# A change to a kernel

A Trainium2 kernel in Tile. Each change is traced through the code before it is run; then its result is given, and at the end why.

## The inputs

From the reference program:

~~~python
D_MODEL = 1024
BATCH = 1
SEQ = 512
DEPTH = 2
HEAD_DIM = 64
ATTN_HEADS = 8
ATTN_KV_HEADS = 2
ATTN_GROUP = ATTN_HEADS // ATTN_KV_HEADS
WINDOW = 128
ATTN_BLOCK = 128
ROPE_THETA = 10000.0
RET_HEADS = 4
RET_DK = 64
RET_DV = 64
RET_CHUNK = 128
GLA_HEADS = 4
GLA_DK = 32
GLA_DV = 64
GLA_CHUNK = 64
GLA_GATE_RANK = 16
GLA_GATE_NORMALIZER = 16.0
EPS = 1e-6
ATTN_W = ATTN_HEADS * HEAD_DIM
RET_W = RET_HEADS * RET_DV
GLA_W = GLA_HEADS * GLA_DV
D_MIX = ATTN_W + RET_W + GLA_W
IN_SIZES = (
    ATTN_HEADS * HEAD_DIM, ATTN_KV_HEADS * HEAD_DIM, ATTN_KV_HEADS * HEAD_DIM, ATTN_W,
    RET_HEADS * RET_DK, RET_HEADS * RET_DK, RET_HEADS * RET_DV, RET_W,
    GLA_HEADS * GLA_DK, GLA_HEADS * GLA_DK, GLA_HEADS * GLA_DV, GLA_W,
    GLA_GATE_RANK,
)
D_IN = sum(IN_SIZES)
IN_SPLITS = [int(s) for s in np.cumsum(IN_SIZES)[:-1]]
GRID_W = 64
CTX_LEN = 256
Q_BLOCK = 128
NEG_INF = -1e30
A_Q_HEADS = 8
A_KV_HEADS = 2
A_GROUP = A_Q_HEADS // A_KV_HEADS
B_HEADS = 8
def setup_inputs(seed=0):
    out = dict(first_inputs(seed))
    for name, value in second_inputs(seed + 1).items():
        if name != "x":
            out[name + "_2"] = value
    return out
def setup_inputs(seed=0):
    import zlib
    import numpy as np
    out = dict(_drawn_inputs(seed))
    spreads = {}
    factors = {'b_mod': 2.86,
     'pre_norm_gain': 3.553,
     'post_norm_gain': 6.371,
     'attn_sinks': 8.0,
     'gla_gate_b': 8.0,
     'gla_norm_gain': 8.0,
     'ev_sink_2': 8.0,
     'ev_q_norm_2': 6.237,
     'od_qk_norm_2': 8.0,
     'od_lambda_2': 8.0,
     'od_subln_2': 2.746}
    for name, (base, spread) in spreads.items():
        noise = np.random.default_rng([zlib.crc32(name.encode()), seed]).standard_normal(out[name].shape)
        drawn = base * np.exp(spread * noise) if base else spread * noise
        out[name] = __import__('jax').numpy.asarray(drawn.astype(out[name].dtype))
    for name, factor in factors.items():
        out[name] = (out[name] * factor).astype(out[name].dtype)
    return out
~~~

## The kernel

This version passes the check below. Parts that the changes do not touch are left out, as marked.

~~~python
import math
from contextlib import ExitStack, contextmanager
from functools import partial
import numpy as np
import concourse.bass as bass
import concourse.tile as tile
from concourse import mybir
from concourse._compat import with_exitstack
F32 = mybir.dt.float32
F32R = mybir.dt.float32r
BF16 = mybir.dt.bfloat16
I32 = mybir.dt.int32
# ... lines 13 to 22 left out
CL = 256
NCT = CL // 128
TK = S + CL
# ... lines 26 to 68 left out
def _units(w, idx):
    k = w.shape[0] // 128
# ... lines 71 to 80 left out
def _xt(x):
    return x.reshape(x.shape[-2], KD, 128).transpose(2, 1, 0)
# ... lines 83 to 91 left out
def _consts():
    c = {}
    c["ident"] = np.eye(128, dtype=np.float32)
# ... lines 95 to 132 left out
    ph = np.repeat([math.pi / 2, 0.0], 64).astype(np.float32)
    c["freq"] = np.c_[f, ph].astype(np.float32)
    rows = np.repeat(np.arange(S // 64), 64)
# ... lines 136 to 147 left out
    sel = np.zeros((128, 2), np.float32)
    for g in range(4):
        for v in range(2):
            sel[32 * g + v, v] = 0.5
    c["mod_sel"] = sel
# ... lines 153 to 155 left out
class Net:
    def __init__(self, ctx, tc, I, out):
        self.tc, self.nc, self.I, self.out = tc, tc.nc, I, out
# ... lines 159 to 161 left out
        self.ps = p("psum", space=PSUM)
# ... lines 163 to 167 left out
        self.std = self.rp, self.bank
    def name(self, s):
        self.n += 1
        return f"{s}_{self.n}"
# ... lines 172 to 178 left out
    def tl(self, pool, shape, dt, tag, bufs):
        return pool.tile(shape, dt, tag=tag, bufs=bufs, name=self.name(tag))
    def pg(self, shape, dt=F32):
        return self.tl(self.sb, shape, dt, "pg", 10)
    def rp(self, shape, dt=F32):
        return self.tl(self.sb, shape, dt, "rp", 9)
    def sm(self, shape, dt=F32):
        return self.tl(self.sb, shape, dt, "sm", 24)
    def area(self, pool, name, **bufs):
        return lambda kind, shape, dt=F32: self.tl(pool, shape, dt, name + kind, bufs[kind])
    def bank(self, shape, tag="b"):
        return self.tl(self.ps, shape, F32, tag, 2)
    def flat(self, shape):
        n = math.prod(shape[1:])
        w = self.wide()[:, 0, :n]
        return w.rearrange("p (t n) -> p t n", n=shape[2]) if len(shape) == 3 else w
# ... lines 195 to 200 left out
    def oy(self, T):
        return [self.oy1(T) for _ in range(2)]
    def new_h(self, T, pool=None):
        if T == S:
            return tuple(self.tl(self.sb, [128, KD, T], F32R, t, 1) for t in ("hh", "hl"))
        t = self.tl(self.sb if pool is None else pool, [128, 2, KD, T], F32R, "hh" if pool is None else "hc", 1)
        return t[:, 0], t[:, 1]
    def const(self, name, shape, dt=F32, src=None):
        t = self.cp.tile(shape, dt, tag=name, name=name)
        self.nc.sync.dma_start(t, self.I[name] if src is None else src)
        return t
    def const_r(self, t, shape, name):
        r = self.cp.tile(shape, F32R, tag=name, name=name)
        self.nc.vector.tensor_copy(r, t)
        return r
    def scr(self, shape, name):
        return self.dr.tile(shape, F32, tag=name, name=name)
    def woven(self, *streams, until=False):
        live = [[g, n, 0, a] for g, n, a in streams]
        first, result = live[0], None
        while live:
# ... lines 222 to 226 left out
            except StopIteration as e:
                live.remove(s)
                if s is first:
# ... lines 230 to 242 left out
    def lagged(self, blocks, front=0, back=0):
        last = None
        for b in blocks:
            with self.ahead(front):
                next(b)
            if last is not None:
# ... lines 249 to 260 left out
    def first(self, g, n):
        for _ in range(n):
            next(g)
            yield
    def steps(self, g):
        for _ in g:
            pass
    @contextmanager
    def ahead(self, n):
# ... lines 270 to 277 left out
        for _ in range(used - 1):
            snap()
    def tick(self):
        if self.bg is None:
            return
        self.due += self.rate
        while self.due >= 1 and self.bg is not None:
            self.due -= 1
            with self.kind("mods"):
                if next(self.bg, self) is self:
# ... lines 288 to 290 left out
    def kind(self, name):
        return self.ahead(self.kinds.get(name, 0))
    def drain(self):
        if self.bg is not None:
# ... lines 295 to 309 left out
    def split(self, src, hi, lo, scale=1.0, eng="pool"):
        if scale == 1.0:
            self.nc.scalar.copy(hi, src)
# ... lines 313 to 317 left out
    def weights(self, src, n, where=None):
        nc = self.nc
        raw = self.tl(self.sb, [128, 1024], F32, "wr", 3)
        with self.kind("load"):
# ... lines 322 to 325 left out
        with self.kind("split"):
            nc.scalar.copy(hi[:, :n], raw[:, :n])
# ... lines 328 to 330 left out
    def dense(self, src, h, T, ks=range(KD), tag="d"):
        hi, lo = self.weights(src, len(ks) * 128)
        ps = self.bank([128, T], tag)
# ... lines 334 to 341 left out
    def dense_tok(self, src, h, T, n, per):
        nt = T // 128
        acc = [self.wide() for _ in range(-(-nt // 2))]
        views = [acc[t // 2][:, t % 2, :n] for t in range(nt)]
        for k0 in range(0, KD, per):
            m = min(per, KD - k0)
            hi, lo = self.weights(src[:, k0:k0 + m, :].rearrange("p k c -> p (k c)"), m * n)
            for t in range(nt):
# ... lines 350 to 359 left out
        for (wh, wl), (hh, hl) in zip(w, hs):
# ... lines 361 to 363 left out
    def rstd_cols(self, sq_tiles, T, groups, width, add=False, al=None):
        nc = self.nc
        nt = T // 128
        groups, add = (self.ones_col, True) if groups is None else (groups, add)
        per = groups.shape[-1]
        n = per if add else per * len(sq_tiles)
        ps = (al or self.std)[1]([128, nt, n])
        m = len(sq_tiles)
        for i, sq in enumerate(sq_tiles):
            for t in range(nt):
                o = ps[:, t, :] if add else ps[:, t, i * per:(i + 1) * per]
                self.mm(o, sq[:, t * 128:t * 128 + 128], groups, i + t == 0, (i, t) == (m - 1, nt - 1))
        ms = self.sm([128, nt, n])
        nc.vector.tensor_scalar(ms, ps, 1.0 / width, EPS, op0=ALU.mult, op1=ALU.add)
        r = self.sm([128, nt, n])
        nc.gpsimd.tensor_tensor(r, ms, self.mhalf[:, None, :].to_broadcast([128, nt, n]), op=ALU.pow)
        return r
    def spread(self, cols, T, reps=None, al=None):
        nt = T // 128
        ps = (al or self.std)[1]([128, T])
        if reps is None:
            src = lambda t: cols[:, t, :].to_broadcast([128, 128])
        else:
            n = 128 // reps
            rep = self.rp([128, nt, n, reps])
            self.nc.vector.tensor_copy(rep, cols[:, :, :, None].to_broadcast([128, nt, n, reps]))
            src = lambda t: rep[:, t].rearrange("p a b -> p (a b)")
        for t in range(nt):
            self.nc.tensor.transpose(ps[:, t * 128:t * 128 + 128], src(t), self.ident)
        return ps
    def square(self, x, T, al=None):
# ... lines 395 to 397 left out
    def square_sums(self, xs, T, al=None):
        out, engine = [], None
        for i, (x, plan) in enumerate(zip(xs, "nnvvvvvv")):
            sq = self.square(x, T, al)
            if plan == "n":
                out.append(sq)
# ... lines 404 to 410 left out
    def rstd(self, sq, T, width=D, al=None):
        r = self.spread(self.rstd_cols(sq, T, None, width, al=al), T, al=al)
        if al is not None:
            return r
        o = (al or self.std)[0]([128, T])
        self.nc.scalar.copy(o, r)
# ... lines 417 to 425 left out
    def prenorm_steps(self, x, T, gain, shift, pool=None, al=None):
        nc = self.nc
        n = x.shape[1]
# ... lines 429 to 434 left out
    def norm_tile(self, h, x, k, T, r, gain, shift, al=None):
# ... lines 436 to 447 left out
    def postnorm_steps(self, x, y, ysq, T, gain, al=None):
# ... lines 449 to 452 left out
    def postnorm_tile(self, x, y, k, T, r, gain, al=None):
# ... lines 454 to 457 left out
    def boundary(self, y, ysq, xsrc, gain, nxt, xdst, early=None):
        nc = self.nc
        with self.phase("x") as ph:
# ... lines 461 to 463 left out
            al = partial(self.tl, ph, dt=F32, tag="bp", bufs=8 if early else 5), self.bank if early else self.flat
            yield
            if y is not None:
                yield from self.postnorm_steps(x, y, ysq, S, gain, al)
            if xdst is not None:
# ... lines 469 to 471 left out
            if nxt is None:
# ... lines 473 to 476 left out
            acc = [self.bank([128, S], "d") for _ in range(2)]
            for _ in range((len(early) - 1) // 2):
# ... lines 479 to 491 left out
    def proj(self, f, ps, y, sq, T, first=True, last=True):
        nc = self.nc
        dst = y[f // 4][:, f % 4, :]
        if first:
            nc.scalar.copy(dst, ps)
        else:
            nc.vector.tensor_add(dst, ps, dst)
        if not last:
            return None
        t = self.square(dst, T)
        if sq is None or f == KD - 1:
# ... lines 503 to 505 left out
    def start(self):
        nc, I = self.nc, self.I
        with self.phase("start") as ph:
# ... lines 509 to 518 left out
            acc = [self.bank([128, S], "d") for _ in range(2)]
            for _ in range(2):
# ... lines 521 to 524 left out
            for c in range(4):
                pieces = []
                for p in range(4):
                    raw = self.tl(ph, [128, 2, 512], F32, "raw", 6)
                    nc.sync.dma_start(raw, I["w_mod_start"][c, :, 2 * p:2 * p + 2, :])
                    pieces.append(raw)
# ... lines 531 to 534 left out
                if c < 3:
                    for u in units[2 * c:2 * c + 2]:
                        src = I["w_in"][0, u].rearrange("p k c -> p (k c)")
                        ws.append(self.weights(src, 1024, (ph, f"u{u}") if u else None))
# ... lines 539 to 550 left out
    def mod_vectors(self, names):
# ... lines 552 to 556 left out
        t = self.sm([128, n, KD])
# ... lines 558 to 563 left out
    def mods_new(self, bias, groups, vecs, name):
        cp = self.common
        outs = [cp.tile([128, n * KD], F32, tag=f"{name}{i}", name=f"{name}{i}") for i, (_, n) in enumerate(vecs)]
        b = cp.tile([128, groups * KD], F32, tag=name + "b", name=name + "b")
        self.nc.sync.dma_start(b, bias)
        key = tuple(v for v, _ in vecs)
# ... lines 570 to 572 left out
    def mod_sum(self, pieces, vecs, order):
        c = self.modc[tuple(v for v, _ in vecs)]
        per, n = pieces[0].shape[1:]
        ps = self.bank([128, n])
# ... lines 577 to 581 left out
    def mod_take(self, ps, pool, bufs):
        t = self.tl(pool, [128, ps.shape[1]], F32, "ms", bufs)
        self.nc.scalar.copy(t, ps)
        return t
    def mod_cols(self, t):
        n = t.shape[1]
        o = self.bank([128, n // 128, 2])
# ... lines 589 to 591 left out
    def mods(self, m, wsrc, groups):
        nc = self.nc
        outs, b, vecs = m
        def finish(t, g, q):
            o = self.mod_cols(t)
            w = slice(g * KD + 2 * q, g * KD + 2 * q + 2)
            for i, (_, n) in enumerate(vecs):
# ... lines 599 to 601 left out
        for g in groups:
            for q in range(4):
                pieces = []
                for p in range(2):
# ... lines 606 to 608 left out
                    pieces.append(raw)
                t = self.mod_take(self.mod_sum(pieces, vecs, (1, 0)), self.mp, 2)
                if last is not None:
# ... lines 612 to 623 left out
    def rope(self, f1, f2, tab, T, scale=1.0):
        nc = self.nc
        out = []
        if tab is None:
            for f in (f1, f2):
                hi, lo = self.rp([128, T], F32R), self.rp([128, T])
                self.split_ps(f(), hi, lo, scale)
                out.append((hi, lo))
# ... lines 632 to 643 left out
        for x in (a, c):
            hi = self.rp([128, T], F32R)
            self.split(x, hi, x, scale, "dve")
            out.append((hi, x))
        return out
    def rope_both(self, x, tab, T):
        nc = self.nc
        hi, m = self.rp([128, T], F32R), self.rp([128, T])
        if tab is None:
            self.split(x, hi, m, 1.0, "dve")
            return hi, m
        cos, sin = tab
        w = self.rp([128, T])
        nc.vector.tensor_tensor(m, x, cos, op=ALU.mult)
        nc.vector.tensor_tensor(w[0:64], x[64:128], sin[64:128], op=ALU.mult)
        nc.vector.tensor_tensor(w[64:128], x[0:64], sin[0:64], op=ALU.mult)
        nc.gpsimd.tensor_sub(m[0:64], m[0:64], w[0:64])
        nc.gpsimd.tensor_add(m[64:128], m[64:128], w[64:128])
        self.split(m, hi, m, 1.0, "dve")
        return hi, m
    def put(self, dst, src):
        self.nc.sync.dma_start(dst, src if src.dtype == F32 else src.bitcast(F32))
    def get(self, dst, src):
        self.nc.sync.dma_start(dst.bitcast(F32), src)
    def q_put(self, scr, pieces, h0, n=4, r=32):
        for xi, parts in enumerate(pieces):
            for hl, t in enumerate(parts):
                o = hl * 2 * r + xi * r
                self.put(scr[o:o + r, h0:h0 + n, :].rearrange("r h t -> h r t"), t)
    def k_put(self, scr, pieces, h0, c0, T, n=4):
        for xi, parts in enumerate(pieces):
            for hl, t in enumerate(parts):
                dst = scr[hl, xi * 32:xi * 32 + 32, h0:h0 + n, c0:c0 + T]
                self.put(dst.rearrange("r h t -> h r t"), t)
    def k_put_both(self, scr, parts, c0, T):
        for hl, t in enumerate(parts):
            for xi in range(2):
                dst = scr[hl, xi * 32:xi * 32 + 32, 0:2, c0:c0 + T]
                self.put(dst.rearrange("r h t -> h r t"), t[xi * 64:xi * 64 + 64])
    def k_get(self, at, scr, h, c0, T):
        out = []
        for hl in range(2):
            t = at("k", [128, T], F32R)
            for d in range(2):
                self.get(t[d * 64:d * 64 + 64], scr[hl, :, h, c0:c0 + T])
            out.append(t)
        return out
    def q_get(self, at, scr, h, T):
        t = at("q", [128, T], F32R)
        self.get(t, scr[:, h, :])
        return t
    def vsplit(self, ps, heads):
        t = self.tl(self.vp, [128, heads, 2, 64], F32R, f"v{heads}", 4)
# ... lines 697 to 703 stand in the diff
        nm = self.sm([128, n])
        sums = self.sm([128, n, 2])
        if packed:
            nc.vector.reduce_max(nm, sp, axis=AX.X, negate=True)
            if sink is not None:
                nc.vector.scalar_tensor_tensor(nm, sink, -1.0, nm, op0=ALU.mult, op1=ALU.min)
        P = []
        for m in range(n):
            s = sp[:, m, :] if packed else sp[m]()
            c = nm[:, m:m + 1]
            if not packed:
                with self.kind("max"):
                    nc.vector.reduce_max(c, s, axis=AX.X, negate=True)
                if sink is not None:
                    nc.vector.scalar_tensor_tensor(c, sink[:, m:m + 1], -1.0, c, op0=ALU.mult, op1=ALU.min)
            p = at("p", [128, s.shape[-1]])
# ... lines 720 to 726 stand in the diff
            nc.vector.tensor_add(r, sums[:, :, 0], sums[:, :, 1])
            nc.vector.reciprocal(r, r)
        else:
            nc.vector.reciprocal(r, sums[:, :, 0])
        return (P, r, sums) if want_sums else (P, r)
    def pv(self, P, kts, vpairs):
        nc = self.nc
        n = len(P) * 128
        o = self.bank([128, n], "d")
        for kt, key in kts:
            pt = self.bank([128, n])
            for m in range(len(P)):
                with self.kind("turn"):
                    nc.tensor.transpose(pt[:, m * 128:m * 128 + 128], P[m][:, kt * 128:kt * 128 + 128], self.ident)
            hl = self.pg([128, n], F32R), self.pg([128, n], F32R)
            self.split_ps(pt, *hl)
            vs = vpairs(key)
# ... lines 744 to 771 stand in the diff
        nc.scalar.activation(t, ps, AF.Tanh, scale=0.5)
        nc.vector.scalar_tensor_tensor(t, t, 1.0, ps, op0=ALU.add, op1=ALU.mult)
        return t
    def headnorm(self, o, gain=None):
        nc = self.nc
        cols = self.rstd_cols([self.square(x, S) for x in o], S, self.blk[:, 0:2], 64)
        for i, x in enumerate(o):
            r = self.spread(cols[:, :, 2 * i:2 * i + 2], S, 64)
            if gain is None:
                nc.vector.tensor_tensor(x, x, r, op=ALU.mult)
            else:
                nc.vector.scalar_tensor_tensor(x, x, gain, r, op0=ALU.mult, op1=ALU.mult)
    def split_o(self, o, T, h, ks=range(KD)):
        for k in ks:
            self.split(o[k // 4][:, k % 4, :], h[0][:, k, :], h[1][:, k, :], 1.0, "dve" if k in [1, 3, 5, 7] else "pool")
        return h
    def out_proj(self, wsrc, h, T, y=None, done=()):
        y, sq = y or self.oy(T), None
        ks = [k for k in range(KD) if k not in done]
        for f in range(KD):
            ps = self.dense(wsrc[f, :, ks[0]:ks[-1] + 1].rearrange("p k c -> p (k c)"), h, T, ks, "db"[f % 2])
            sq = self.proj(f, ps, y, sq, T, not done)
            yield
        return y, sq
    def out_head(self, wsrc, h, T, y, ks):
        for f in range(KD):
            ps = self.dense(wsrc[f, :, ks[0]:ks[-1] + 1].rearrange("p k c -> p (k c)"), h, T, ks, "d")
            self.proj(f, ps, y, None, T, True, False)
            yield
    def result(self, g):
        return self.weave((g, 1, 0))
    def angles(self):
        nc, I = self.nc, self.I
        new = lambda dt=F32: self.pg([128, S], dt)
        pi_ = new(I32)
        nc.sync.dma_start(pi_, I["positions"].to_broadcast([128, S]))
        fr = self.const("freq", [128, 2])
        a = new()
        nc.vector.tensor_copy(a, pi_)
        nc.vector.tensor_scalar(a, a, fr[:, 0:1], None, op0=ALU.mult)
        k, ki = new(), new(I32)
        two_pi = 2 * math.pi
        for unit, bits, parts in ((two_pi * 4096, 7, 5), (two_pi, 8, 4)):
            nc.vector.tensor_scalar(k, a, 1.0 / unit, None, op0=ALU.mult)
# ... lines 816 to 834 left out
    def load_angles(self, tab):
        out = []
        for i, t in enumerate(tab):
            d = self.tl(self.vp, [128, S], F32, f"tab{i}", 1)
            self.nc.sync.dma_start(d, t.rearrange("h r t -> (h r) t"))
            out.append(d)
        return out
    def load_tab(self, src, T, pool):
        out = []
        for i in range(2):
            d = self.tl(pool, [128, T], F32, f"tab{i}", 1)
            self.nc.sync.dma_start(d, src[:, i, :T])
            out.append(d)
        return out
    def gla(self, q, k, gv, ga, l, o, ph):
        nc = self.nc
        gw, gb = self.gw[l], self.gb[l]
        lg = self.bank([128, NT, 128])
# ... lines 853 to 855 left out
        e = self.pg([128, NT, 128])
# ... lines 857 to 872 left out
        tot = self.sm([128, 2])
        fx = self.tl(ph, [128, 2, 128], F32, "fx", 1)
        def factors(p):
# ... lines 876 to 878 left out
            for t in (1, 2, 0, 3):
                ps = self.bank([128, 3, 128])
# ... lines 881 to 891 left out
        def level(zk, zq):
            kh, kl = self.pg([128, N2], F32R), self.pg([128, N2], F32R)
# ... lines 894 to 896 left out
            for h in range(4):
                r = slice(32 * h, 32 * h + 32)
                nc.scalar.copy(qb[0][r, :, h, :], v4(zq[r]))
                self.lo(qb[1][r, :, h, :], v4(zq[r]), qb[0][r, :, h, :], eng="dve" if h in [0, 1, 2, 3] else "pool")
            return kh, kl, qb
        def pair(lv, jk, jq):
            kh, kl, qb = lv
            ps = self.bank([128, 4, 128])
# ... lines 905 to 908 left out
        def prod(parts):
            z = self.pg([128, N2])
# ... lines 911 to 916 left out
        def diagonal(lvl, t0):
            if 0 <= lvl < 7 and lvl % 3 == 0 and t0 == 0:
                fs[0] = factors(lvl // 3)
            m = self.gla_mask[:, lvl, None, :].to_broadcast([128, 4, 128])
# ... lines 921 to 930 left out
        yield from self.lagged(diagonal(lvl, t0) for lvl in (7, 0, 1, 2, 3, 4, 5, 6) for t0 in range(0, NT, HT))
# ... lines 932 to 938 left out
        acc = [self.wide() for _ in range(2)]
        for jt in range(NT):
            for i0 in range(jt - jt % 2, NT, 2):
                its = range(max(i0, jt), i0 + 2)
                n = len(its) * 128
                hl = [self.tl(ph, [128, 4, n], F32R, "A", 2) for _ in range(2)]
# ... lines 945 to 958 left out
        for h in range(4):
            self.halves(acc[h // 2][:, h % 2, :], [(o[h // 2][64 * (h % 2):64 * (h % 2) + 64], lambda a: a)], S)
    def retention(self, at, qscr, kscr, vscr, o):
        nc = self.nc
        accs = []
        def blocks():
            for h in range(4):
                q, k = self.q_get(at, qscr, h, S), self.k_get(at, kscr, h, 0, S)
                dec = at("q", [128, S])
                nc.sync.dma_start(dec, self.I["decay"][:, h])
                v = at("v", [128, NT, 128], F32R)
                self.get(v, vscr[:, :, h, :])
                for jt in range(NT):
                    yield block(h, jt, q, k, dec, v)
        def block(h, jt, q, k, dec, v):
            n = S - jt * 128
            ps = self.bank([128, n])
            c = slice(jt * 128, jt * 128 + 128)
            self.mms(ps, [(kk[:, c], q[:, jt * 128:]) for kk in k])
            p = self.pg([128, n])
            nc.vector.tensor_tensor(p, ps, dec[:, :n], op=ALU.mult)
            hi, lo = self.pg([128, n], F32R), self.pg([128, n], F32R)
            self.split(p, hi, lo)
            yield
            if jt == 0:
                accs.append(self.bank([128, S], "d"))
            acc = accs[-1]
            self.mm(acc[:, jt * 128:], v[:, jt, :], hi, jt == 0, False)
            self.mm(acc[:, jt * 128:], v[:, jt, :], lo, False, jt == NT - 1)
            if jt == NT - 1:
                self.halves(acc, [(o[h // 2][64 * (h % 2):64 * (h % 2) + 64], lambda a: a)], S)
        return self.lagged(blocks(), 0, -50)
    def window1(self, at, qscr, kscr, vscr, sink, o):
        def blocks():
            for g in range(2):
                kh, kl = self.k_get(at, kscr, g, 0, S)
                q = [self.q_get(at, qscr, 4 * g + m, S) for m in range(4)]
                v = at("v", [128, NT, 128], F32R)
                self.get(v, vscr[:, :, g, :])
                for b in range(NT):
                    yield block(g, b, kh, kl, q, v)
        def block(g, b, kh, kl, q, v):
            sp = self.wide().rearrange("p a (c n) -> p (a c) n", c=2)
            k0 = max(b - 1, 0) * 128
            kc = slice(k0, k0 + 256)
            for m in range(4):
                qq = q[m][:, b * 128:b * 128 + 128]
# ... lines 1006 to 1014 stand in the diff
        def fm(i):
            return ready.pop(i) if i in ready else self.dense(I["w_in"][l, i].rearrange("p k c -> p (k c)"), h, S, tag="d")
        ob = self.oy1(S)
        og, orr = [ob[:, 2], ob[:, 3]], [ob[:, 0], ob[:, 1]]
        rq, rk = self.scr([128, 4, S], f"rq{l}"), self.scr([2, 64, 4, S], f"rk{l}")
        aq, ak = self.scr([128, 8, S], f"aq{l}"), self.scr([2, 64, 2, S], f"ak{l}")
        rv, av = self.scr([128, NT, 4, 128], f"rv{l}"), self.scr([128, NT, 2, 128], f"av{l}")
        gates = self.scr([128, KD, S], f"gate{l}")
        def values(v, n, dst):
            hl = self.rp([128, n, 2, 64], F32R)
            src = v.rearrange("p (h d) -> p h d", d=64)
            self.split_ps(src, hl[:, :, 0, :], hl[:, :, 1, :])
            self.put(dst, hl.rearrange("p h a d -> p h (a d)"))
        def project1():
            tab = self.load_angles(self.rtab)
            self.q_put(rq, self.rope(partial(fm, 2), partial(fm, 3), tab, S), 0)
            yield
            self.k_put(rk, self.rope(partial(fm, 4), partial(fm, 5), tab, S), 0, 0, S)
            yield
            for t, v in enumerate(self.dense_tok(I["w_tok_b"][l], h, S, 384, 2)):
                values(v[:, 0:256], 4, rv[:, t])
                values(v[:, 256:384], 2, av[:, t])
            yield
        late = 2
        def project2():
            tab = self.load_angles(self.atab)
            self.k_put_both(ak, self.rope_both(fm(6), tab, S), 0, S)
            yield
            for g in range(2):
                self.q_put(aq, self.rope(partial(fm, 7 + 2 * g), partial(fm, 8 + 2 * g), tab, S, 0.125), 4 * g)
                yield
            yield from gate_units(range(done, 8 - late))
        def gate_units(units):
            for i in units:
                self.put(gates[:, (6, 7, 4, 5, 0, 1, 2, 3)[i], :], self.silu2(fm(11 + i), S))
                yield
        q, k = (self.tl(self.c1, [128, S], F32, "q", 2) for _ in range(2))
        nc.scalar.activation(q, fm(0), AF.Copy, scale=32 ** -0.5)
        yield
        nc.scalar.copy(k, fm(1))
        yield
        p1 = project1()
        done = len(ready)
        self.steps(gate_units(range(done)))
        gv, ga = [], []
        for v in self.dense_tok(I["w_tok_a"][l], h, S, 272, 3):
            gv.append(self.vsplit(v[:, 0:256], 4))
            t = self.sm([128, 16])
            nc.scalar.copy(t, v[:, 256:272])
            ga.append(t)
        if l == 0:
            self.setup1()
        gt = self.bank([16, S])
        for t in range(NT):
            nc.tensor.transpose(gt[:, t * 128:t * 128 + 128], ga[t], self.ident)
        gaT = self.pg([16, S])
        nc.scalar.copy(gaT, gt)
# ... lines 1072 to 1097 left out
    def setup(self):
        nc, I = self.nc, self.I
        self.ident = self.const("ident", [128, 128])
        self.ident_r = self.const_r(self.ident, [128, 128], "ident_r")
# ... lines 1102 to 1112 left out
    def setup1(self):
        nc, I = self.nc, self.I
        self.gla_mask = self.cp.tile([128, 8, 128], U8, name="gla_mask")
        for p in range(2):
            t = self.pg([128, 4, 128])
# ... lines 1118 to 1120 left out
        for p in range(3):
            t = self.pg([128, 3, 128])
            nc.sync.dma_start(t, I["gla_w"][:, 3 * p:3 * p + 3])
            nc.vector.tensor_copy(self.gla_w[:, 3 * p:3 * p + 3], t)
        t = self.pg([128, 2, 256])
# ... lines 1126 to 1128 left out
        self.sink1 = self.const("sink1", [128, 16], src=I["attn_sinks"].to_broadcast([128, 16]))
        self.gla_gain = self.const("gla_gain", [128, 2])
        self.gw, self.gb = [], []
        for l in range(2):
            self.gw.append(self.const(f"gw{l}", [16, 128], src=I["gla_gate_w"][l]))
            self.gb.append(self.const(f"gb{l}", [1, 128], src=I["gla_gate_b"][l:l + 1]))
# ... lines 1135 to 1139 left out
    def setup2(self):
        nc, I = self.nc, self.I
        self.cp = self.common
        t = self.pg([128, 384])
        nc.sync.dma_start(t, I["bmask"])
        self.bmask = self.const_r(t, [128, 384], "bmask_r")
        self.sink2 = self.const("sink2", [128, 8], src=I["ev_sink"].to_broadcast([128, 8]))
# ... lines 1147 to 1151 left out
        lp = self.pg([128, 4, 64])
        nc.sync.dma_start(lp, I["od_lambda"].to_broadcast([128, 256]))
        pr = self.pg([128, 2, 64])
        nc.vector.tensor_tensor(pr, lp[:, 0::2, :], lp[:, 1::2, :], op=ALU.mult)
        sm = self.sm([128, 2])
        nc.vector.reduce_sum(sm, pr, axis=AX.X)
        nc.scalar.activation(sm, sm, AF.Exp)
        self.lam = self.cp.tile([128, 1], F32, name="lam")
        nc.vector.tensor_sub(self.lam, sm[:, 0:1], sm[:, 1:2])
# ... lines 1161 to 1170 left out
    def vtrans(self, ps, T, c0):
        nc = self.nc
        v = self.rp([128, T])
        nc.scalar.copy(v, ps)
        pt = self.bank([128, T])
        for t in range(T // 128):
            nc.tensor.transpose(pt[:, t * 128:t * 128 + 128], v[:, t * 128:t * 128 + 128], self.ident)
# ... lines 1178 to 1182 left out
    def latent(self, fs, T, gains, pool):
        nc = self.nc
        xs = []
        for f in fs:
            x = self.rp([128, T])
            nc.scalar.copy(x, f())
            xs.append(x)
        r = self.rstd([self.square(x, T) for x in xs], T, len(xs) * 128)
        out = []
        for i, (x, g) in enumerate(zip(xs, gains)):
# ... lines 1193 to 1195 left out
            out.append(hl)
        return out
    def even_project(self, h, T, c0, rope, pool):
        nc, I = self.nc, self.I
# ... lines 1200 to 1204 left out
        def window():
# ... lines 1206 to 1208 left out
            for g in range(2):
                self.q_put(sc["q"], self.rope(partial(fm, 1 + 2 * g), partial(fm, 2 + 2 * g), tab, T, 0.125), 4 * g)
# ... lines 1211 to 1213 left out
        def latent():
            (ck,) = self.latent([partial(fm, 6)], T, [self.mla_gain[:, 2:3]], pool)
            hi, lo = self.weights(I["ev_w_ukv"], 1024)
            for i in range(4):
                w = slice(i * 128, i * 128 + 128)
                ps = self.three(self.bank([128, T], "d"), [(hi[:, w], lo[:, w])], [ck])
# ... lines 1220 to 1224 left out
            for t in range(T // 128):
                tok = slice(t * 128, t * 128 + 128)
                ps = self.bank([128, 512], "d")
# ... lines 1228 to 1242 left out
                nc.vector.tensor_add(lo, lo, b)
                self.split(lo, hi, lo)
            else:
                self.split_ps(ps[0:32], hi, lo)
            for hl, p in enumerate((hi, lo)):
                self.put(self.ekp[hl, :, c0:c0 + T], p)
            yield
            cq = self.latent([partial(fm, 7), partial(fm, 8)], T, [self.mla_gain[:, 0:1], self.mla_gain[:, 1:2]], pool)
            sb = 96 ** -0.5
            yield
            def up(hi, lo, i):
                w = [slice(i * 256 + k * 128, i * 256 + k * 128 + 128) for k in range(2)]
                return self.three(self.bank([128, T], "d"), [(hi[:, s], lo[:, s]) for s in w], cq)
            src = I["ev_w_uq"].rearrange("p i k c -> p (i k c)")
            w = self.weights(src[:, 0:1024], 1024)
            for i in range(4):
                parts = self.rp([128, T], F32R), self.rp([128, T])
                self.split_ps(up(*w, i), *parts, sb)
                for hl, p in enumerate(parts):
                    self.put(sc["qn"][hl * 64:hl * 64 + 64, 2 * i:2 * i + 2, :].rearrange("r h t -> h r t"), p)
            yield
            w = self.weights(src[:, 1024:], 512)
            self.q_put(sc["qp"], self.rope(partial(up, *w, 0), partial(up, *w, 1), tab, T, sb), 0, 8, 16)
            yield
        return sc, window, latent
    def even_window(self, at, qs, o):
        def blocks():
            for g in range(2):
                kh, kl = self.k_get(at, self.eka, g, 0, TK)
                q = [self.q_get(at, qs, 4 * g + m, S) for m in range(4)]
                v = at("v", [128, TK // 128, 128], F32R)
                self.get(v, self.eva[:, :, g, :])
                for b in range(NT):
                    yield block(g, b, kh, kl, q, v)
        def block(g, b, kh, kl, q, v):
            t0, t1 = max(b - 1, 0), min(b + 1, NT - 1)
            n = (t1 - t0 + 1) * 128
            loc = slice(CL + t0 * 128, CL + t0 * 128 + n)
            mask = self.bmask[:, 128 if b == 0 else 0:][:, :n]
            def score(m):
                w = self.wide()
                qq = q[m][:, b * 128:b * 128 + 128]
                self.mms(w[:, 0, 512 - n:], [(qq, kh[:, loc]), (qq, kl[:, loc]), (self.ident_r, mask)])
                self.mms(w[:, 1, :CL], [(qq, kh[:, :CL]), (qq, kl[:, :CL])])
# ... lines 1287 to 1295 stand in the diff
            for g in range(2):
                kh, kl = self.k_get(at, self.eka, g, 0, CL)
                q = [self.q_get(at, qs, 4 * g + m, CL) for m in range(4)]
                v = at("v", [128, NCT, 128], F32R)
                self.get(v, self.eva[:, :NCT, g, :])
                for b in range(NCT):
                    yield block(g, b, kh, kl, q, v)
        def block(g, b, kh, kl, q, v):
            sp = self.wide().rearrange("p a (c n) -> p (a c) n", c=2)
            for m in range(4):
                qq = q[m][:, b * 128:b * 128 + 128]
# ... lines 1307 to 1314 stand in the diff
        for c in range(0, K, 512):
            e = min(c + 512, K)
            self.mms(w[:, c // 512, :e - c], [(q, k[:, c:e]) for q, k in pairs])
        return w.rearrange("p a c -> p (a c)")[:, :K]
    def even_latent(self, at, sc, T, K, o):
        nt = T // 128
# ... lines 1321 to 1326 stand in the diff
            qp = at("q", [128, T], F32R)
            for d in range(2):
                self.get(qp[d * 64:d * 64 + 64], sc["qp"][:, hd, :])
            v = at("v", [128, K // 128, 128], F32R)
            self.get(v, self.evb[:, :K // 128, hd, :])
# ... lines 1332 to 1341 stand in the diff
        xs, sq = [], []
        for f in fs:
            x = self.rp([128, T])
            nc.scalar.copy(x, f())
            xs.append(x)
            sq.append(self.square(x, T))
        r = self.spread(self.rstd_cols(sq, T, self.blk[:, 2:6], 64, True), T, 32)
        for x, g in zip(xs, gains):
            nc.vector.scalar_tensor_tensor(x, x, g, r, op0=ALU.mult, op1=ALU.mult)
        return xs
    def qknorm_both(self, ps, T, gain):
        nc = self.nc
        nt = T // 128
        x = self.rp([128, T])
        nc.scalar.copy(x, ps)
        cols = self.rstd_cols([self.square(x, T)], T, self.blkk, 64)
        rep = self.rp([128, nt, 2, 2, 32])
        for i in range(2):
            nc.vector.tensor_copy(rep[:, :, i], cols[:, :, :, None].to_broadcast([128, nt, 2, 32]))
        r = self.bank([128, T])
        for t in range(nt):
            nc.tensor.transpose(r[:, t * 128:t * 128 + 128], rep[:, t].rearrange("p a b c -> p (a b c)"), self.ident)
        nc.vector.scalar_tensor_tensor(x, x, gain, r, op0=ALU.mult, op1=ALU.mult)
        return x
    def odd_project(self, h, T, c0, rope, pool):
        nc, I = self.nc, self.I
        W = I["od_w_in"]
        fm = lambda i: self.dense(W[i].rearrange("p k c -> p (k c)"), h, T, tag="d")
        g = self.qk_gain
        tab = self.load_tab(I["rope2"], T, pool) if rope else None
        sc = dict(c=self.scr([128, 8, T], "oqc"), d=self.scr([128, 8, T], "oqd")) if rope else None
        def values(i):
            for t, v in enumerate(self.dense_tok(I[f"od_w_tok{i}"], h, T, 384 - 128 * i, 2 + 2 * i)):
                hl = self.rp([128, 2, 2, 128], F32R)
                src = v[:, 0:256].rearrange("p (h d) -> p h d", h=2)
                self.split_ps(src, hl[:, 0], hl[:, 1])
                self.put(self.ovd[:, c0 // 128 + t, :, 2 * i:2 * i + 2, :].rearrange("p a h d -> p a (h d)"),
                         hl.rearrange("p a h d -> p a (h d)"))
                if i == 0:
                    vc = self.rp([128, 2, 2, 64], F32R)
                    src = v[:, 256:384].rearrange("p (g d) -> p g d", g=2)
                    self.split_ps(src, vc[:, :, 0], vc[:, :, 1])
                    self.put(self.ovc[:, c0 // 128 + t], vc.rearrange("p g a d -> p g (a d)"))
            yield
        def diff(i):
            self.k_put(self.okd, self.rope(partial(fm, 1 + 2 * i), partial(fm, 2 + 2 * i), tab, T), 4 * i, c0, T)
            yield
            if rope:
                self.q_put(sc["d"], self.rope(partial(fm, 5 + 2 * i), partial(fm, 6 + 2 * i), tab, T, 0.125), 4 * i)
                yield
        def keys():
            self.k_put_both(self.okc, self.rope_both(self.qknorm_both(fm(0), T, g[:, 4:5]), tab, T), c0, T)
            yield
        def queries(i):
            n = self.qknorm([partial(fm, 9 + 2 * i), partial(fm, 10 + 2 * i)], T, [g[:, 0:1], g[:, 1:2]])
            self.q_put(sc["c"], self.rope(lambda: n[0], lambda: n[1], tab, T, 0.125), 4 * i)
            yield
        return sc, values, diff, keys, queries
    def odd_gqa(self, at, qs, o):
        def blocks():
            for g in range(2):
                kh, kl = self.k_get(at, self.okc, g, 0, TK)
                v = at("v", [128, TK // 128, 128], F32R)
                self.get(v, self.ovc[:, :, g, :])
                q = [self.q_get(at, qs, 4 * g + m, S) for m in range(4)]
                for b in range(NT):
                    yield block(g, b, kh, kl, v, q)
        def block(g, b, kh, kl, v, q):
# ... lines 1410 to 1417 stand in the diff
        q = [self.q_get(at, qs, 2 * h + j, S) for j in range(2)]
        v = [at("v", [128, TK // 128, 128], F32R) for _ in range(2)]
        for a in range(2):
            self.get(v[a], self.ovd[:, :, a, h, :])
        return k, q, v
    def odd_diff(self, ats, qs, o, ready):
        nc = self.nc
        at = ats[1]
        def block(h):
            k, q, v = ready.pop(h) if h in ready else self.diff_get(ats[h % 2], qs, h)
            A = []
            rn = self.sm([128, NT])
            for t in range(NT):
                tok = slice(t * 128, t * 128 + 128)
                score = lambda j: self.scores([(q[j][:, tok], kk) for kk in k[j]], TK)
                P, r, sums = self.softmax(at, [partial(score, j) for j in range(2)], want_sums=True)
                nc.vector.tensor_scalar(rn[:, t:t + 1], r[:, 0:1], -1.0, None, op0=ALU.mult)
                c = self.sm([128, 1])
                nc.vector.tensor_scalar(c, sums[:, 0, 0:1], r[:, 1:2], self.lam, op0=ALU.mult, op1=ALU.mult)
                nc.vector.scalar_tensor_tensor(P[0], P[1], c, P[0], op0=ALU.mult, op1=ALU.subtract)
                A.append(P[0])
            yield
            ps = self.pv(A, [(i, i) for i in range(TK // 128)],
                         lambda i: [(v[0][:, i, :], 0), (v[0][:, i, :], 1), (v[1][:, i, :], 0)])
            x = self.pg([128, S])
            rs = self.pg([128, S])
            nc.scalar.copy(rs, self.spread(rn[:, :, None], S))
            nc.vector.tensor_tensor(x, ps, rs, op=ALU.mult)
            r = self.rstd([self.square(x, S)], S, 128)
            nc.vector.scalar_tensor_tensor(o[:, h, :], x, self.subln, r, op0=ALU.mult, op1=ALU.mult)
        return self.lagged((block(h) for h in range(4)), -50)
    def ffn(self, l, h, T, hid_new, ready={}):
        nc, I = self.nc, self.I
        wi, wo = I["ffn_w_in"], I["ffn_w_out"]
        y, sq = self.oy(T), None
        for gi, (j0, n) in enumerate(HGROUPS):
            hid = hid_new()
            for j in range(n):
                pg, pu = (ready.pop(2 * (j0 + j) + i) if ready else
                          self.dense(wi[l, i * NFH + j0 + j].rearrange("p k c -> p (k c)"), h, T, tag="db"[i])
                          for i in range(2))
                g = self.silu2(pg, T)
                nc.vector.scalar_tensor_tensor(g, g, 0.5, pu, op0=ALU.mult, op1=ALU.mult)
                self.split(g, hid[0][:, j, :], hid[1][:, j, :], 1.0, "dve" if j in ([0, 2, 4, 6], [7])[l] else "pool")
# ... lines 1462 to 1479 left out
    def run(self):
        nc, I = self.nc, self.I
# ... lines 1482 to 1517 left out
        with self.phase("c2") as self.c2:
# ... lines 1519 to 1565 left out
            with self.phase("ctx") as cx:
                with self.phase("ffn") as ph:
                    self.mp = ph
                    self.background(self.mods(ada[1], I["ada_w"][1], (1, 0, 2, 4, 3, 5)), 1.3)
                    hid = lambda: [self.tl(ph, [128, KD, S], F32R, "hid", 2) for _ in range(2)]
# ... lines 1571 to 1575 left out
                _, val, diff, keys, _ = self.odd_project(done["result"], CL, 0, False, cx)
# ... lines 1577 to 1579 left out
        with self.phase("odd") as ph:
# ... lines 1581 to 1596 left out
            with self.phase("diff") as pa:
                ats.append(self.area(pa, "d", k=4, q=2, v=2, p=8))
                self.weave((self.odd_diff(ats, sc["d"], o[1], ready), 4, 100), (self.out_head(I["od_w_out"], h, S, y, range(4)), 10.37, 0))
        self.split_o(o, S, h, range(4, 8))
        with self.phase("early") as ph:
            early = []
            def prepare():
                for u in range(4):
                    src = I["ffn_w_in"][1, u % 2 * NFH + u // 2].rearrange("p k c -> p (k c)")
                    early.append(self.weights(src, 1024, (ph, f"u{u}")))
# ... lines 1607 to 1612 left out
            with self.phase("ffn") as ph:
                hid = lambda: [self.tl(ph, [128, KD, S], F32R, "hid", 2) for _ in range(2)]
# ... lines 1615 to 1663 left out
def kernel(**inputs):
# ... lines 1665 to 1668 left out
    I = {k: nc.dram_tensor(f"in_{k}", v.shape, mybir.dt.from_np(v.dtype), kind="ExternalInput").ap()
         for k, v in arrays.items()}
    out = nc.dram_tensor("out_0", (128, KD, S), F32, kind="ExternalOutput").ap()
# ... lines 1672 to 1676 left out
~~~

## The check

Each version is built for the chip and then run in the instruction-level simulator with its race detector on. The run must end, and the outputs must be finite and agree with the reference within bounds. A version can fail by a data race, a semaphore race, a deadlock, NaN or inf, wrong values, a read of memory that it has not written, or a refusal by the build. The simulator fills memory that was never written with NaN and refuses most reads of bytes that still belong to an earlier tile. Tile gives a tile its slot at its first write; tiles of one tag take their slots in the order in which the code first writes them, while other ready work may be reordered; a deadlock over slots is found when the kernel is built. The race detector takes semaphore waits and drains, with what follows from them, as order. Queue order serves between TensorE's matmuls and transposes, except in the row-tile case below; on another engine it does not order a compute instruction's write after an earlier compute instruction's read, whatever the distance. It also counts as data races, when nothing orders them, two engines on one PSUM bank and 32-partition quadrant, reads included; two matmuls from different row tiles of one tiling mode into one bank and quadrant; and two Pool instructions in which different Q7 cores both read or both write the same 16 partitions, the cores being counted from each operand's start partition. A wait on an engine's compute instruction covers its earlier compute instructions. Most reads of SBUF or PSUM bytes last written under another tensor's name are refused, padding included.

## Change 1, to the kernel above

~~~diff
--- before.py
+++ after.py
@@ -697,7 +697,7 @@
         src = ps.rearrange("p (h d) -> p h d", d=64)
         self.split_ps(src, t[:, :, 0, :], t[:, :, 1, :])
         return t
-    def softmax(self, at, sp, sink=None, want_sums=False):
+    def softmax(self, at, sp, sink=None, want_sums=False, r=None):
         nc = self.nc
         packed = not isinstance(sp, list)
         n = sp.shape[1] if packed else len(sp)
@@ -720,7 +720,7 @@
             with self.kind("exp"):
                 nc.scalar.activation(p, s, AF.Exp, bias=c, accum_out=sums[:, m, 0:1])
             P.append(p)
-        r = self.sm([128, n])
+        r = self.sm([128, n]) if r is None else r
         if sink is not None:
             nc.vector.tensor_add(nm, nm, sink)
             nc.scalar.activation(sums[:, :, 1], nm, AF.Exp)
@@ -744,28 +744,37 @@
             for i, (v, part) in enumerate(vs):
                 self.mm(o, v, hl[part], kt == kts[0][0] and i == 0, kt == kts[-1][0] and i == len(vs) - 1)
         return o
-    def halves(self, ps, dst, T, r=None):
+    def halves(self, ps, dst, T):
         with self.kind("out"):
-            self.add_halves(ps, dst, T, r)
-    def add_halves(self, ps, dst, T, r):
+            self.add_halves(ps, dst, T)
+    def add_halves(self, ps, dst, T):
         nc = self.nc
         t = self.pg([64, T])
         nc.scalar.copy(t, ps[64:128])
-        if r is None:
-            for d, sel in dst:
-                nc.vector.tensor_add(d, sel(ps[0:64]), sel(t))
-            return
-        rs = self.pg([64, T])
-        nc.scalar.copy(rs, self.spread(r[:, :, None], T)[0:64])
-        nc.vector.tensor_add(t, ps[0:64], t)
         for d, sel in dst:
-            nc.gpsimd.tensor_tensor(d, sel(t), sel(rs), op=ALU.mult)
-    def heads_out(self, ps, o, g, b, r):
+            nc.vector.tensor_add(d, sel(ps[0:64]), sel(t))
+    def repeat(self, r):
+        n = r.shape[1]
+        t = self.pg([128, n, 64])
+        self.nc.gpsimd.tensor_copy(t, r[:, :, None].to_broadcast([128, n, 64]))
+        return t
+    def scale_pairs(self, o, rs):
+        nc = self.nc
+        n = o.shape[1]
+        ps = self.bank([128, n, 128])
+        for i in range(n):
+            nc.tensor.transpose(ps[:, i, :], rs[:, 2 * i:2 * i + 2, :].rearrange("p a b -> p (a b)"), self.ident)
+        t = self.pg([128, n, 128])
+        nc.scalar.copy(t, ps)
+        nc.gpsimd.tensor_tensor(o, o, t, op=ALU.mult)
+    def heads_out(self, ps, o, g, b, rs):
         dst = []
         for par in range(2):
             d = o[64 * par:64 * par + 64, 2 * g:2 * g + 2, b * 128:b * 128 + 128]
             dst.append((d, lambda a, par=par: a.rearrange("p (m q) -> p m q", m=4)[:, par::2, :]))
-        self.halves(ps, dst, 512, r)
+        self.halves(ps, dst, 512)
+        with self.kind("out"):
+            self.scale_pairs(o[:, 2 * g:2 * g + 2, b * 128:b * 128 + 128], rs)
     def silu2(self, ps, T):
         nc = self.nc
         t = self.rp([128, T])
@@ -1006,9 +1015,10 @@
                 self.mms(sp[:, m, :], [(qq, kh[:, kc]), (qq, kl[:, kc]), (self.ident_r, self.amask[:, min(b, 1), :])])
             P, r = self.softmax(at, sp, sink[:, 4 * g:4 * g + 4])
             yield
+            rs = self.repeat(r)
             kts = [(0, 0)] if b == 0 else [(0, b - 1), (1, b)]
             ps = self.pv(P, kts, lambda t: [(v[:, t, :], i) for i in range(2)])
-            self.heads_out(ps, o, g, b, r)
+            self.heads_out(ps, o, g, b, rs)
         return self.lagged(blocks())
     def layer1(self, l, h, ready):
         nc, I = self.nc, self.I
@@ -1287,9 +1297,10 @@
                 return w.rearrange("p a c -> p (a c)")[:, 512 - n:512 + CL]
             P, r = self.softmax(at, [partial(score, m) for m in range(4)], self.sink2[:, 4 * g:4 * g + 4])
             yield
+            rs = self.repeat(r)
             kts = [(i, NCT + t0 + i) for i in range(n // 128)] + [(n // 128 + i, i) for i in range(NCT)]
             ps = self.pv(P, kts, lambda t: [(v[:, t, :], i) for i in range(2)])
-            self.heads_out(ps, o, g, b, r)
+            self.heads_out(ps, o, g, b, rs)
         return self.lagged(blocks())
     def even_ctx_window(self, at, qs, o):
         def blocks():
@@ -1307,8 +1318,9 @@
                 self.mms(sp[:, m, :], [(qq, kh), (qq, kl)])
             P, r = self.softmax(at, sp, self.sink2[:, 4 * g:4 * g + 4])
             yield
+            rs = self.repeat(r)
             ps = self.pv(P, [(i, i) for i in range(NCT)], lambda t: [(v[:, t, :], i) for i in range(2)])
-            self.heads_out(ps, o, g, b, r)
+            self.heads_out(ps, o, g, b, rs)
         return self.lagged(blocks())
     def scores(self, pairs, K):
         w = self.wide()
@@ -1321,6 +1333,7 @@
         kp = at("kp", [128, K], F32R)
         for i in range(4):
             self.get(kp[32 * i:32 * i + 32], self.ekp[i // 2, :, :K])
+        rr = []
         def block(hd):
             kh, kl = self.k_get(at, self.ekn, hd, 0, K)
             qn = self.q_get(at, sc["qn"], hd, T)
@@ -1332,10 +1345,16 @@
             def score(t):
                 tok = slice(t * 128, t * 128 + 128)
                 return self.scores([(qn[:, tok], kh), (qn[:, tok], kl), (qp[:, tok], kp)], K)
-            P, r = self.softmax(at, [partial(score, t) for t in range(nt)])
-            yield
+            if hd % 2 == 0:
+                rr.append(self.sm([128, nt, 2]))
+            P, _ = self.softmax(at, [partial(score, t) for t in range(nt)], r=rr[-1][:, :, hd % 2])
+            yield
+            if hd % 2:
+                rs = self.repeat(rr[-1].rearrange("p t a -> p (t a)"))
             ps = self.pv(P, [(i, i) for i in range(K // 128)], lambda i: [(v[:, i, :], a) for a in range(2)])
-            self.halves(ps, [(o[64 * (hd % 2):64 * (hd % 2) + 64, hd // 2, :], lambda a: a)], T, r)
+            self.halves(ps, [(o[64 * (hd % 2):64 * (hd % 2) + 64, hd // 2, :], lambda a: a)], T)
+            if hd % 2:
+                self.scale_pairs(o[:, hd // 2, :].rearrange("p (t q) -> p t q", q=128), rs)
         return self.lagged((block(hd) for hd in range(8)), 0, 30)
     def qknorm(self, fs, T, gains):
         nc = self.nc
@@ -1410,8 +1429,9 @@
             score = lambda m: self.scores([(q[m][:, b * 128:b * 128 + 128], k) for k in (kh, kl)], TK)
             P, r = self.softmax(at, [partial(score, m) for m in range(4)])
             yield
+            rs = self.repeat(r)
             ps = self.pv(P, [(i, i) for i in range(TK // 128)], lambda i: [(v[:, i, :], a) for a in range(2)])
-            self.heads_out(ps, o, g, b, r)
+            self.heads_out(ps, o, g, b, rs)
         return self.lagged(blocks(), 0, 30)
     def diff_get(self, at, qs, h):
         k = [self.k_get(at, self.okd, 2 * h + j, 0, TK) for j in range(2)]
~~~

### Trace

1. The hunks, in order.
 - `softmax` takes an optional `r`; without it an `sm` tile is made as before.
 - `halves`/`add_halves` drop `r`, the `pg` tile `rs [64, T]` and its `spread` bank. Only the copy of `ps[64:128]` and the vector add into `o` stay.
 - `repeat` makes a `pg` tile `[128, n, 64]` written by gpsimd. `scale_pairs` makes one `b` bank `[128, n, 128]`, transposes into it, copies to a `pg` tile and multiplies `o` in place on gpsimd.
 - `heads_out` takes `rs` and calls `scale_pairs` on `o[:, 2g:2g+2, b*128:...]`.
 - `window1`, `even_window`, `even_ctx_window` and `odd_gqa` call `repeat(r)` after the yield.
 - `even_latent` gets a list `rr`, appends an `sm` tile `[128, nt, 2]` on even `hd`, gives column `hd % 2` to `softmax`, and on odd `hd` calls `repeat(rr[-1]...)` and `scale_pairs`.

2. `softmax` with a given `r`. In `even_latent` there is no sink, so the writer is `nc.vector.reciprocal(r, sums[:, :, 0])` with output `[128, nt]`, element step 2. For `T = 512`, nt is 4, and both operands have shape `[128, 4]`. An SBUF write with step 2 in fp32 is aligned to its element size. Other callers pass no `r` and get their own tile. The shape is sound.

3. `repeat`, plain callers. `r` is `[128, 4]`, and `r[:, :, None].to_broadcast([128, 4, 64])` matches the tile. Source and destination are SBUF, so gpsimd is legal; the Trainium skill ("GPSIMD Engine Reference") denies it only PSUM. Its destination is 1024 bytes per partition inside a `pg` slot that elsewhere holds `[128, 512]` fp32, 2048 bytes. For `even_latent` n = 8 gives 8·64·4 = 2048 bytes, which also fits.

4. `scale_pairs` indices. For `heads_out`, n = 2, rs is `[128, 4, 64]`, and i = 0 takes m = 0, 1 while i = 1 takes m = 2, 3. The transpose puts partition `a*64 + b` at reciprocal m = 2i + a for query q. The unscaled sums are placed with `[:, par::2, :]`, so partition half par and plane i hold m = 2i + par. The factors line up. The transpose input is `[128, 128]`, the bank is 2·128·4 = 1024 bytes, or 2048 bytes for n = 4, so one bank suffices. The first trip (g = 0, b = 0) and last (g = 1, b = 3) touch planes 0:2 and 2:4, columns 0:128 and 384:512, all inside `o`.

5. Does the in-place multiply on gpsimd race with the vector adds? `nc.vector.tensor_add(d, ...)` writes both halves of `o` first; the multiply then reads and writes all 128 partitions of the same tile. These are tile accesses of different engines, whose read-after-write Tile tracks and turns into waits. Its second operand `t` is in SBUF, copied from `ps` by scalar. All operands start at partition 0, so each Q7 core keeps its own 16 partitions. This closes.

6. Do the removed lines take a needed ordering away? The old multiply wrote `d` from gpsimd after a vector add into `t`. Now the vector add writes `d` directly; with one PSUM input `ps[0:64]` and one SBUF input `t`, both at partition 0. No two-PSUM operand arises, and nothing depended on `rs` elsewhere.

7. Slots of `pg`. `rs` gets its slot at the gpsimd copy and holds it through `pv`. For K = 768, `pv` makes 6 pairs of `hl`, each free after its matmuls. With rs held, nine of the ten slots still cycle, and a pair needs two. The woven partners' holdings stand partly in left-out lines, so a total cannot be formed; nothing printed shows a cycle. The bank in `scale_pairs` replaces the one that `spread` took, in the same tag `b` with 2 slots.

8. Now which tile does `rr[-1]` name when it is evaluated? `block` is a generator, run by `lagged`: for each `b` it does `next(b)`, and only afterwards, `if last is not None`, deals with the previous one. The inner lines are left out, but the printed part fixes that the new block's first half precedes the rest of the last block. Tracing for T = 512:
 - `next(0)`: append A; softmax writes A[:, :, 0].
 - `next(1)`: no append; softmax writes A[:, :, 1]. Then block 0 finishes; it is even, so neither `repeat` nor `scale_pairs` runs.
 - `next(2)`: `hd % 2 == 0`, append B; softmax writes B[:, :, 0].
 - block 1 finishes: `rs = self.repeat(rr[-1].rearrange(...))`. The list end is now B, not A.

9. Who has written B's eight values per partition at that point? Only the step-2 reciprocal of head 2, columns 0 of each t. Column 1 is written by head 3's softmax, reached by `next(3)` after block 1 is done. The gpsimd copy in `repeat` reads `p (t a)`, all eight values. Four of them have no earlier write under that tile. Tile cannot order the copy after a write that comes later in the code; that later write waits for the read instead.

10. Does the slot hold something harmless? `sm` has 24 slots shared by `softmax`, `rstd_cols` and setup. B's bytes either belonged to an earlier `sm` tile, and the simulator refuses such a read, or were never written and hold NaN. Either way, the read itself is of bytes B does not own by writing. A middle trip repeats it: block 3 finishes after `next(4)` has appended C. At the end block 7 has no successor, so `rr[-1]` is its own tile D, and only that pair is right.

11. Do the other callers share this? They use local `r` of each generator frame, kept across the yield, so block b's `rs` comes from block b's softmax. `odd_diff` does not call the changed pieces with new arguments. The fault is confined to `even_latent`, in both its T = S use and any T = CL use (nt = 2).

12. Weighing. Shapes, engines and PSUM use of the new code hold. The `pg` pressure is a possible but unshown build deadlock. The read of B's odd column is fixed by the code's order on every schedule and comes before wrong scaling could reach an output. The forecast is a refused read of unwritten or stale `sm` bytes in the `repeat` copy of head 1.

Verdict before the run: it reads memory that it has not written, or goes out of bounds (chance of passing: 3 in 100).

### Result

The version deadlocked.

~~~text
DeadlockException: Deadlock detected!
Tile wr_2726_11346 (needed by I-11347, InstDMACopy from kernel.py::322) is waiting for a slot of tag 'wr' of pool 'work' (bufs=3); all of that tag's slots are held by wr_2678_11121, wr_2682_11152, wr_2722_11315.
Tile wh_2679_11123 (needed by I-11125, InstTensorCopy from kernel.py::327) is waiting for a slot of tag 'wh' of pool 'work' (bufs=2); all of that tag's slots are held by wh_2670_11055, wh_2674_11086.
Tile ev_2628_10910 (needed by I-10911, InstDMACopy from kernel.py::667) is waiting for a slot of tag 'ev' of pool 'lat_2552' (bufs=1); all of that tag's slots are held by ev_2574_10724.
Tile b_2648_10981 (needed by I-10982, InstMatmult from kernel.py::740) is waiting for a slot of tag 'b' of pool 'psum' (bufs=2); all of that tag's slots are held by b_2642_10959, b_2645_10970.
Tile ek_2687_11189 (needed by I-11190, InstDMACopy from kernel.py::667) is waiting for a slot of tag 'ek' of pool 'lat_2552' (bufs=2); all of that tag's slots are held by ek_2624_10899, ek_2625_10902.
Tile eq_2689_11195 (needed by I-11196, InstDMACopy from kernel.py::667) is waiting for a slot of tag 'eq' of pool 'lat_2552' (bufs=2); all of that tag's slots are held by eq_2626_10905, eq_2627_10907.
Tile s_2636_10935 (needed by I-10936, InstMatmult from kernel.py::301) is waiting for a slot of tag 's' of pool 'psum' (bufs=2); all of that tag's slots are held by s_2632_10915, s_2634_10925.
Tile ep_2633_10923 (needed by I-10924, InstActivation from kernel.py::721) is waiting for a slot of tag 'ep' of pool 'lat_2552' (bufs=4); all of that tag's slots are held by ep_2578_10736, ep_2580_10746, ep_2582_10756, ep_2584_10766.
If the tiles on a line above must be live at the same time, raise bufs= for their tag or give some of them another tag.
  line 1692, in kernel: with tile.TileContext(nc) as tc:
~~~

## Trying a fix

Step 8 found it: `rr[-1]` names the next pair's tile. `repeat` therefore awaits the next head's reciprocal, behind `ep_2633`; later `pg` splits queue behind `repeat`, so `b_2642` and `b_2645` stay held and `ep_2578` to `ep_2584` never free. The fix tried is to bind the tile before the yield.

~~~diff
--- before.py
+++ after.py
@@ -1348,8 +1348,9 @@
             if hd % 2 == 0:
                 rr.append(self.sm([128, nt, 2]))
-            P, _ = self.softmax(at, [partial(score, t) for t in range(nt)], r=rr[-1][:, :, hd % 2])
+            pair = rr[-1]
+            P, _ = self.softmax(at, [partial(score, t) for t in range(nt)], r=pair[:, :, hd % 2])
             yield
             if hd % 2:
-                rs = self.repeat(rr[-1].rearrange("p t a -> p (t a)"))
+                rs = self.repeat(pair.rearrange("p t a -> p (t a)"))
             ps = self.pv(P, [(i, i) for i in range(K // 128)], lambda i: [(v[:, i, :], a) for a in range(2)])
             self.halves(ps, [(o[64 * (hd % 2):64 * (hd % 2) + 64, hd // 2, :], lambda a: a)], T)
~~~

Each generator frame now keeps its own pair's tile, so the odd head's `repeat` reads two columns already written, and waits on nothing that needs the held `ep` slots. The remaining risk is `rs` holding one of ten `pg` slots through `pv`, and the pair tile one of 24 `sm` slots over two heads, beside woven streams partly left out. Indices and PSUM use hold, so a pass is likely. Chance of passing: 86 in 100.

The patched version passed the check.

The run confirms that binding the pair's tile before the yield removes the deadlock and leaves right outputs in the simulator; the patched version was not run on a chip. It does not confirm the queue behind `repeat` link by link, since the message has no `pg` line. The patch cures the fault, drops no part of the change and gives up no overlap. `retention` also looks up shared state after its yield, in `acc = accs[-1]`, but there the append comes after the yield too, and the second halves run in block order, so each block gets its own head's bank.

## Why change 1 failed

The rule that decides the case is stated with the check: tiles of one tag are first written in the order in which the code writes them. In `pv` the `hl` tiles are `pg` tiles that the code writes after `rs`, so they wait for its first write even while slots are free, and without them `split_ps` cannot empty the `b` banks.

Before the change, `r` was a local of each generator frame, so every reciprocal read after the yield was the block's own. The `pg` tile for the factors was then written in `add_halves`, after all of `pv`, and held back no split of that `pv`.

On a chip. The build stops while the instructions are being ordered, so no program exists and nothing reaches a chip.

The trace in hindsight. Steps 8 and 9 found the faulty line, `rr[-1]`, and the right tile, but step 9 followed only column 1, the half nobody had written. It noted that column 0 comes from "the step-2 reciprocal of head 2" and did not ask what that written half makes the copy wait for.

Step 7 dismissed `pg` with "nine of the ten slots still cycle". That counts capacity and ignores order: `rs` is first written before every `hl` of the same `pv`, so a stalled `rs` stalls them with slots free.

Step 12 then called the refused read fixed "on every schedule" and ranked the deadlock below it as mere pressure. The build orders instructions first, so a deadlock there precedes any simulated read. Whether column 1 would have been refused was not run. The patched version keeps `rs` in `pg` with the same slots, so step 7's pressure alone is not a fault.

To carry over. When a lagged generator looks up shared state such as `list[-1]` after its yield, work out which block wrote that element and follow the wait on its written part as well as the unwritten part. A tile whose first write waits on a later block also holds back every later first write of its tag, even with slots free.
